# A change to a kernel

A Trainium2 kernel in raw Bass. Each change is traced through the code before it is run; then its result is given, and at the end why.

## The inputs

From the reference program:

~~~python
D_MODEL = 2048
BATCH = 1
SEQ = 512
DEPTH = 1
DEC_BATCH = 8
DEC_SEQ = 16
PAST_LEN = 1024
CHUNK = 64
HEAD_DIM = 128
H_FOX = 8
H_BAND = 8
W_FOX = H_FOX * HEAD_DIM
W_BAND = H_BAND * HEAD_DIM
LEFT_CHUNKS = 8
BAND_CHUNKS = LEFT_CHUNKS + 1
BAND_WINDOW = LEFT_CHUNKS * CHUNK
REL_MAX = 128
Q_BLOCK = 128
N_KEYS = 128
N_EXPERTS = N_KEYS * N_KEYS
PEER_HEADS = 8
PEER_TOPK = 16
PEER_QDIM = 256
PEER_HALF = PEER_QDIM // 2
PEER_BLOCK = 128
EPS = 1e-6
FORGET_BIAS = 3.0
ADA_SCALE = 0.5
C_IN = 3 * W_FOX + H_FOX + 3 * W_BAND + 2 * D_MODEL
kernel_name = 'fox_band_peer_adaln_streaming_step'
_drawn_inputs = setup_inputs
def setup_inputs(seed: int = 0) -> dict:
    key = jax.random.key(seed)
    ks = jax.random.split(key, 24)
    nrm = lambda k, shape, s: jax.random.normal(k, shape, jnp.float32) * s
    band_len = min(BAND_WINDOW, PAST_LEN)
    return {
        'x_prompt': nrm(ks[0], (BATCH, SEQ, D_MODEL), 1.0),
        'x_sample': nrm(ks[1], (DEC_BATCH, DEC_SEQ, D_MODEL), 1.0),
        'c_prompt': nrm(ks[2], (BATCH, D_MODEL), 1.0),
        'c_sample': nrm(ks[3], (DEC_BATCH, D_MODEL), 1.0),
        'cache_fox_k': nrm(ks[4], (DEPTH, DEC_BATCH, PAST_LEN, H_FOX, HEAD_DIM), 1.0),
        'cache_fox_v': nrm(ks[5], (DEPTH, DEC_BATCH, PAST_LEN, H_FOX, HEAD_DIM), 1.0),
        'cache_fox_logf': jax.nn.log_sigmoid(FORGET_BIAS + nrm(ks[6], (DEPTH, DEC_BATCH, PAST_LEN, H_FOX), 1.0)),
        'cache_band_k': nrm(ks[7], (DEPTH, DEC_BATCH, band_len, H_BAND, HEAD_DIM), 1.0),
        'cache_band_v': nrm(ks[8], (DEPTH, DEC_BATCH, band_len, H_BAND, HEAD_DIM), 1.0),
        'w_ada': nrm(ks[9], (DEPTH, D_MODEL, 6 * D_MODEL), ADA_SCALE * D_MODEL ** -0.5),
        'b_ada': nrm(ks[10], (DEPTH, 6 * D_MODEL), 0.01),
        'norm_mix': 1.0 + nrm(ks[11], (DEPTH, D_MODEL), 0.01),
        'norm_ffn': 1.0 + nrm(ks[12], (DEPTH, D_MODEL), 0.01),
        'w_in': nrm(ks[13], (DEPTH, D_MODEL, C_IN), D_MODEL ** -0.5),
        'b_forget': FORGET_BIAS + nrm(ks[14], (DEPTH, H_FOX), 0.5),
        'rel_bias': nrm(ks[15], (DEPTH, H_BAND, 2 * REL_MAX + 1), 0.5),
        'w_branch_fox': nrm(ks[16], (DEPTH, W_FOX, D_MODEL), W_FOX ** -0.5),
        'w_branch_band': nrm(ks[17], (DEPTH, W_BAND, D_MODEL), W_BAND ** -0.5),
        'w_out': nrm(ks[18], (DEPTH, D_MODEL, D_MODEL), D_MODEL ** -0.5),
        'w_query': nrm(ks[19], (DEPTH, D_MODEL, PEER_HEADS * PEER_QDIM), D_MODEL ** -0.5),
        'sub_keys': nrm(ks[20], (DEPTH, PEER_HEADS, 2, N_KEYS, PEER_HALF), PEER_HALF ** -0.5),
        'expert_u': nrm(ks[21], (DEPTH, N_EXPERTS, D_MODEL), D_MODEL ** -0.5),
        'expert_v': nrm(ks[22], (DEPTH, N_EXPERTS, D_MODEL), 1.0),
        'norm_final': 1.0 + nrm(ks[23], (D_MODEL,), 0.01),
    }
def setup_inputs(seed=0):
    import zlib
    import numpy as np
    out = dict(_drawn_inputs(seed))
    spreads = {}
    factors = {'cache_fox_logf': 13.344,
     'cache_band_k': 2.686,
     'norm_mix': 5.972,
     'norm_ffn': 11.108,
     'rel_bias': 2.801,
     'norm_final': 33.128}
    for name, (base, spread) in spreads.items():
        noise = np.random.default_rng([zlib.crc32(name.encode()), seed]).standard_normal(out[name].shape)
        drawn = base * np.exp(spread * noise) if base else spread * noise
        out[name] = __import__('jax').numpy.asarray(drawn.astype(out[name].dtype))
    for name, factor in factors.items():
        out[name] = (out[name] * factor).astype(out[name].dtype)
    return out
~~~

## The kernel

This version passes the check below. Parts that the changes do not touch are left out, as marked.

~~~python
from contextlib import ExitStack
import numpy as np
import concourse.bass as bass
from concourse import mybir
F32 = mybir.dt.float32
F32R = mybir.dt.float32r
U32 = mybir.dt.uint32
ALU = mybir.AluOpType
ACT = mybir.ActivationFunctionType
AX = mybir.AxisListType
P = 128
D = 2048
DC = D // P
TP = 512
NB, TS = 8, 16
T = TP + NB * TS
TT = T // P
HALF = T // 2
KT = 8
NC9 = 1 + NB
H = 8
HD = 128
PAST = 1024
# ... lines 24 to 31 left out
NKEY = 128
TOPK = 16
GROUP = 8
NGROUP = NKEY // GROUP
GB = 32
NGB = T // GB
RAW, SPLIT = 4, 2
class Chip:
    def __init__(self, nc, ctx):
# ... lines 41 to 49 left out
        self.ident = self.sb("ident", [P, P], F32)
# ... lines 51 to 55 left out
        self.scores = ctx.enter_context(nc.psum_tensor("scores", [P, 3 * 512], F32))
        rest = ctx.enter_context(nc.psum_tensor("rest", [P, 5 * 512], F32))
        self.bank = [self.scores[:, b * 512:(b + 1) * 512] for b in range(3)]
# ... lines 59 to 73 left out
def first_then_loop(eng, count, step):
    step(0, True)
    with eng.Fori(1, count) as i:
        step(i, False)
# ... lines 78 to 104 left out
def build_ada(c, w_ada, b_ada, cond):
# ... lines 106 to 109 left out
    with ExitStack() as tmp:
# ... lines 111 to 118 left out
        turned, read_out = c.sem("ada_turned"), c.sem("ada_read_out")
# ... lines 120 to 182 left out
def build_norm(c, name, x_dram, gain, scale_row, shift_row, out_dram=None):
    nc = c.nc
    with ExitStack() as tmp:
# ... lines 186 to 191 left out
        sem = {n: c.sem(f"{name}_{n}") for n in
               ("gain_in", "squared", "summed", "sum_done", "var", "root", "rstd_ready", "mult_ready",
                "normed", "affine", "sample_a", "sample", "hi", "lo", "out_used")}
        x_in = [c.sem(f"{name}_x_in{q}") for q in range(4)]
        stored = [c.sem(f"{name}_stored{b}") for b in range(2)]
# ... lines 197 to 285 left out
class WeightStream:
# ... lines 287 to 294 left out
        self.used = c.sem(f"{name}_used")
# ... lines 296 to 302 left out
    def divide(self, pool, count):
        pool.sem_inc(self.split, RAW)
        pool.sem_inc(self.used, SPLIT)
        with pool.Fori(0, count // RAW) as i:
            for s in range(RAW):
                n = i * RAW + s
                pool.wait_ge(self.loaded[s], i * 16 + 16)
                pool.wait_ge(self.used, n + 1)
# ... lines 311 to 315 left out
    def multiply(self, pe, n, slot, out, x_hi, x_lo, k0, start, stop, chunk_ready=None):
# ... lines 317 to 325 left out
        mm.then_inc(self.used, 1)
def build_projection(c, w_heads, w_forget, b_forget, proj, logf):
    nc = c.nc
    NM = 6 * H
    with ExitStack() as tmp:
# ... lines 331 to 339 left out
        stored = [c.sem(f"proj_stored{b}") for b in range(2)]
        forget, fstep, fact, fstored = c.sem("forget_product"), c.sem("forget_step"), c.sem("forget_act"), c.sem("forget_stored")
        out = [c.halves(0), c.halves(2)]
        with nc.Block() as block:
# ... lines 344 to 372 left out
            def _(act):
# ... lines 374 to 378 left out
                def evacuate(i, first):
                    for b in range(2):
                        m = i * 2 + b
                        act.wait_ge(ws.used, m * 2 + (2 + SPLIT))
                        if not first:
                            act.wait_ge(stored[b], i * 16)
                        act.activation(stage[:, b, 0:HALF], out[b][0], ACT.Copy).then_inc(half0, 1)
                        act.wait_ge(half0, m + 3)
                        act.wait_ge(half1, m + 3)
                        act.dma_start(proj[m], stage[:, b, :]).then_inc(stored[b], 16)
                first_then_loop(act, NM // 2, evacuate)
                for b in range(2):
                    act.wait_ge(stored[b], 16 * (NM // 2))
            @block.vector
            def _(dve):
# ... lines 394 to 408 left out
                def evacuate(i, first):
                    for b in range(2):
                        dve.wait_ge(ws.used, (i * 2 + b) * 2 + (2 + SPLIT))
                        if not first:
                            dve.wait_ge(stored[b], i * 16)
                        dve.tensor_copy(stage[:, b, HALF:T], out[b][1]).then_inc(half1, 1)
                first_then_loop(dve, NM // 2, evacuate)
def build_forget_sums(c, logf, cache_logf, negf_p, negf_s):
    nc = c.nc
    NK = PAST // P
    with ExitStack() as tmp:
# ... lines 420 to 426 left out
        summed, copied, stored = c.sem("forget_summed"), c.sem("negf_copied"), c.sem("negf_stored")
        with nc.Block() as block:
# ... lines 429 to 435 left out
            def _(sp):
                sp.dma_start(lp[:], logf[0:TP].rearrange("(t p) h -> p t h", p=P)).then_inc(small_in, 16)
                sp.dma_start(ls[:], cache_logf).then_inc(small_in, 16)
                sp.dma_start(ln[:], logf[TP:T].rearrange("(b i) h -> i b h", i=TS)).then_inc(small_in, 16)
                sp.wait_ge(copied, 2)
                sp.dma_start(negf_p, out_p[:]).then_inc(stored, 16)
                sp.dma_start(negf_s, out_s[:]).then_inc(stored, 16)
                sp.wait_ge(stored, 32)
            @block.tensor
            def _(pe):
                pe.wait_ge(small_in, 48)
                pe.wait_ge(made, 1)
                for k in reversed(range(TP // P)):
                    mm = pe.matmul(c.bank[3][0:H, k * P:TP], lp[:, k, :], triangle[:, 0:TP - k * P],
                                   start=(k == TP // P - 1), stop=(k == 0), skip_group_check=True)
                mm.then_inc(summed, 1)
                pe.matmul(c.bank[2][0:NB * H, 0:TS], ln[:].rearrange("i b h -> i (b h)"), triangle[0:TS, 0:TS],
                          start=True, stop=False, skip_group_check=True)
                for k in reversed(range(NK)):
                    for b, end in enumerate((512, 1024, PAST + TS)):
                        at = max(k * P, b * 512)
                        if at < end:
                            mm = pe.matmul(c.bank[b][0:NB * H, at - b * 512:end - b * 512], ls[:, k, :],
                                           triangle[:, at - k * P:end - k * P],
                                           start=(b < 2 and k == 4 * b + 3), stop=(k == 0), skip_group_check=True)
                mm.then_inc(summed, 1)
            @block.vector
            def _(dve):
# ... lines 464 to 466 left out
                for b in range(2):
                    dve.tensor_copy(out_s[:, b * 512:(b + 1) * 512], c.bank[b][0:NB * H, :])
                dve.tensor_copy(out_s[:, PAST:PAST + TS], c.bank[2][0:NB * H, 0:TS]).then_inc(copied, 1)
def build_prompt_attention(c, name, proj, base, yt, negf_p=None, rel=None):
    nc = c.nc
    NQ = TP // P
    with ExitStack() as tmp:
        qkv = c.sb(f"{name}_qkv", [P, 2, 3, TP], F32, tmp)
        q = c.sb(f"{name}_q", [P, 2, TP], F32, tmp)
        v = c.sb(f"{name}_v", [P, NQ, P], F32, tmp)
        prob = c.sb(f"{name}_prob", [P, NQ, TP], F32, tmp)
        prob_t = c.sb(f"{name}_prob_t", [P, NQ, TP], F32, tmp)
        stat = c.sb(f"{name}_stat", [P, 3, NQ], F32, tmp)
        y = c.sb(f"{name}_y", [P, 2, TP], F32, tmp)
        if rel is None:
            bias = c.sb(f"{name}_bias", [1, H * TP], F32, tmp)
        else:
            bias = c.sb(f"{name}_bias", [P, H, TP], F32, tmp)
        sem = {n: c.sem(f"{name}_{n}") for n in
               ("bias_in", "bias_ready", "q", "v_turned", "v", "scores", "maxed", "exped", "recip", "prob",
                "turned", "prob_t", "y_product", "y")}
        loaded = [c.sem(f"{name}_loaded{b}") for b in range(2)]
        stored = [c.sem(f"{name}_stored{b}") for b in range(2)]
        with nc.Block() as block:
            @block.sync
            def _(sp):
                if rel is None:
                    sp.dma_start(bias[:], negf_p.rearrange("h t -> (h t)").unsqueeze(0)).then_inc(sem["bias_in"], 16)
                else:
                    row = rel.shape[1]
                    sp.dma_start(bias[:], bass.AP(tensor=rel.tensor, offset=rel.offset + RPAD - (TP - P - REL) - (P - 1),
                                                  ap=[[1, P], [row, H], [1, TP]])).then_inc(sem["bias_in"], 16)
# ... lines 499 to 505 stand in the diff
            if rel is not None:
                @block.gpsimd
                def _(pool):
                    pool.wait_ge(sem["bias_in"], 16)
                    pool.memset(bias[P // 2:P, :, TP - P // 2:TP], NEG).then_inc(sem["bias_ready"], 1)
            @block.tensor
            def _(pe):
                if rel is None:
                    pe.wait_ge(sem["bias_in"], 16)
                else:
                    pe.wait_ge(sem["bias_ready"], 1)
                def head(i, first):
# ... lines 518 to 528 stand in the diff
                            if not (first and b == 0):
                                pe.wait_ge(sem["exped"], (h - 1) * NQ + (t + 1))
                            out = c.bank[t][:, 0:n]
                            if rel is None:
                                pe.matmul(c.bank[t][:, t * P:n], c.ident[:], c.causal[:], start=True, stop=False,
                                          skip_group_check=True)
                            pe.matmul(out, q[:, b, t * P:(t + 1) * P], qkv[:, b, 1, 0:n], start=(rel is not None), stop=False,
                                      skip_group_check=True)
                            if rel is None:
                                mm = pe.matmul(out, c.ones[0:1, :], bias[0:1, bass.ds(h * TP, n)], start=False, stop=True,
                                               skip_group_check=True)
# ... lines 540 to 545 stand in the diff
                            if not (first and b == 0 and t < 2):
                                pe.wait_ge(sem["prob_t"], r - 1)
# ... lines 548 to 571 stand in the diff
                            if not (first and b == 0):
# ... lines 573 to 578 stand in the diff
                                           c.bank[5 + t % 2][:, 0:(t + 1) * P].rearrange("p (k q) -> p k q", q=P),
                                           ACT.Copy).then_inc(sem["prob_t"], 1)
                first_then_loop(act, H // 2, head)
            @block.vector
            def _(dve):
                def head(i, first):
# ... lines 585 to 592 stand in the diff
                            dve.tensor_reduce(stat[:, 0, t:t + 1], c.bank[t][:, 0:(t + 1) * P], AX.X, ALU.max,
                                              negate=True).then_inc(sem["maxed"], 1)
                        for t in range(NQ):
                            r = h * NQ + t
                            dve.wait_ge(sem["exped"], r + 1)
                            dve.reciprocal(stat[:, 2, t:t + 1], stat[:, 1, t:t + 1]).then_inc(sem["recip"], 1)
# ... lines 599 to 609 stand in the diff
                    for b in range(2):
                        pool.wait_ge(sem["y"], i * 2 + (b + 1))
                        pool.dma_start(yt[i * 2 + b, :, 0:TP], y[:, b]).then_inc(stored[b], 16)
                for b in range(2):
                    pool.wait_ge(stored[b], 16 * (H // 2))
def build_sample_attention(c, name, proj, base, yt, past, k_cache, v_cache, negf_s=None, rel=None):
    nc = c.nc
    L = past + TS
    NK = past // P
    NT = H * past // 2048
    HT = H // NT
    KV = NK // NT
    NBK = past // 512
    with ExitStack() as tmp:
        k_ring = c.sb(f"{name}_k_ring", [P, NT, HT, past], F32, tmp)
        v_ring = c.acc[:].rearrange("p k t -> p (k t)")[:, 0:NT * 2048].rearrange(
            "p (s b n) -> p s b n", s=NT, b=KV)
        new = c.sb(f"{name}_new", [P, 3, H, P], F32, tmp)
        q_pad = c.sb(f"{name}_q_pad", [P, H, P + TS], F32, tmp)
        k_new = c.sb(f"{name}_k_new", [P, H, TS], F32, tmp)
        v_new = c.sb(f"{name}_v_new", [P, H, TS], F32, tmp)
        v_rows = c.sb(f"{name}_v_rows", [TS, H * HD], F32, tmp)
        prob = c.sb(f"{name}_prob", [P, L], F32, tmp)
        prob_t = c.sb(f"{name}_prob_t", [P, NK + 1, P], F32, tmp)
        stat = c.sb(f"{name}_stat", [P, 3], F32, tmp)
        o_rows = c.sb(f"{name}_o_rows", [TS, H * HD], F32, tmp)
        y = c.sb(f"{name}_y", [P, H, P], F32, tmp)
        if rel is None:
            bias = c.sb(f"{name}_bias", [H, L], F32, tmp)
# ... lines 639 to 646 stand in the diff
        s_bank = lambda j: c.bank[j]
        with nc.Block() as block:
            @block.sync
            def _(sp):
                for j in range(3):
                    sp.dma_start(new[:, j], proj[base + j * H:base + (j + 1) * H, :, TP:T].rearrange(
                        "h p t -> p h t")).then_inc(sem["new_in"], 16)
                if rel is not None:
                    row = rel.shape[1]
                    for h in range(H):
                        sp.dma_start(bias[(H - 1 - h) * TS:(H - h) * TS, :],
                                     bass.AP(tensor=rel.tensor, offset=rel.offset + h * row + RPAD - (past - REL) - (TS - 1),
                                             ap=[[1, TS], [1, L]])).then_inc(sem["bias_in"], 16)
                def load(b, first):
                    if rel is None:
                        if not first:
                            sp.wait_ge(sem["scores"], b)
                        sp.dma_start(bias[:], negf_s[b]).then_inc(sem["bias_in"], 16)
                    for s in range(NT):
                        if not first:
                            sp.wait_ge(sem["k_used"], b * NT + (s + 1 - NT))
                        sp.dma_start(k_ring[:, s].rearrange("p h n -> p (h n)"), k_cache[b * NT + s]).then_inc(k_in[s], 16)
                    for s in range(NT):
                        if not first:
                            sp.wait_ge(sem["v_used"], b * NT + (s + 1 - NT))
                        sp.dma_start(v_ring[:, s].rearrange("p b n -> p (b n)"), v_cache[b * NT + s]).then_inc(v_in[s], 16)
                first_then_loop(sp, NB, load)
                sp.wait_ge(sem["y"], NB)
                sp.dma_start(yt[:, :, TP:T].rearrange("h p t -> p h t"), y[:]).then_inc(sem["stored"], 16)
                sp.wait_ge(sem["stored"], 16)
            @block.gpsimd
            def _(pool):
                pool.memset(q_pad[:], 0.0).then_inc(sem["zeroed"], 1)
            @block.tensor
            def _(pe):
                if rel is not None:
# ... lines 683 to 691 stand in the diff
                            h = s * HT + hh
                            for j in range(NBK):
                                mm = pe.matmul(s_bank(j)[:], q_flat[:, h * P:(h + 1) * P],
                                               k_ring[:, s, hh, j * 512:(j + 1) * 512], start=(h == 0), stop=False,
                                               skip_group_check=True)
                            pe.matmul(s_bank(NBK)[:, 0:TS], q_flat[:, h * P:(h + 1) * P], k_new[:, h, :],
                                      start=(h == 0), stop=False, skip_group_check=True)
                        mm.then_inc(sem["k_used"], 1)
                    if rel is None:
                        pe.wait_ge(sem["bias_in"], b * 16 + 16)
                    rows = c.head_rows[:].rearrange("k h i -> k (h i)") if rel is None else c.flip[:]
                    for j in range(NBK):
                        pe.matmul(s_bank(j)[:], rows, bias[:, j * 512:(j + 1) * 512], start=False, stop=True, skip_group_check=True)
                    mm = pe.matmul(s_bank(NBK)[:, 0:TS], rows, bias[:, past:L], start=False, stop=(rel is not None),
                                   skip_group_check=True)
                    if rel is None:
# ... lines 708 to 713 stand in the diff
                        mm = pe.transpose(c.bank[3 + k // 4][:, (k % 4) * P:(k % 4 + 1) * P], prob[:, k * P:(k + 1) * P], c.ident[:])
# ... lines 715 to 722 stand in the diff
                            out = c.bank[6 + h // 4][0:TS, (h % 4) * HD:(h % 4 + 1) * HD]
                            if k < NK:
# ... lines 725 to 734 stand in the diff
                        mm = pe.transpose(c.bank[5][:, P + h * TS:P + (h + 1) * TS], o_rows[:, h * HD:(h + 1) * HD],
# ... lines 736 to 754 stand in the diff
                                       ACT.Copy).then_inc(sem["prob_t"], 1)
                    act.wait_ge(sem["turned"], b * (NBK + 1) + (NBK + 1))
                    act.activation(prob_t[0:TS, NK, :], c.bank[5][0:TS, 0:P], ACT.Copy).then_inc(sem["prob_t"], 1)
                first_then_loop(act, NB, sequence)
            @block.vector
# ... lines 760 to 784 stand in the diff
        self.sample = c.sb(f"{name}_sample", [P, NB, TS], F32, tmp)
        self.scaled, self.added = c.sem(f"{name}_scaled"), c.sem(f"{name}_added")
    def add(self, dve, n, m, out):
        c, gate = self.c, lambda lo, hi: self.c.ada[:, m + self.row * DC, lo:hi]
        tail = out[1][:, TP - HALF:HALF].rearrange("p (b i) -> p b i", i=TS)
        acc_tail = c.acc[:, m, TP:T].rearrange("p (b i) -> p b i", i=TS)
        dve.wait_ge(self.added, n + 2)
        dve.tensor_tensor(self.sample[:], tail, gate(1, NC9).unsqueeze(2).broadcast_to([P, NB, TS]),
                          ALU.mult).then_inc(self.scaled, 1)
        dve.scalar_tensor_tensor(out=c.acc[:, m, 0:HALF], in0=out[0], scalar=gate(0, 1),
                                 in1=c.acc[:, m, 0:HALF], op0=ALU.mult, op1=ALU.add)
        dve.scalar_tensor_tensor(out=c.acc[:, m, HALF:TP], in0=out[1][:, 0:TP - HALF], scalar=gate(0, 1),
                                 in1=c.acc[:, m, HALF:TP], op0=ALU.mult, op1=ALU.add)
        dve.wait_ge(self.scaled, n + 1)
        dve.tensor_tensor(acc_tail, acc_tail, self.sample[:], ALU.add).then_inc(self.added, 1)
def build_merge(c, name, tiles, yt, first_branch):
    nc = c.nc
    with ExitStack() as tmp:
# ... lines 803 to 807 left out
        hi, lo, gate, scaled, merged = (c.sem(f"{name}_{n}") for n in ("hi", "lo", "gate", "scaled", "merged"))
        with nc.Block() as block:
# ... lines 810 to 816 left out
            def _(act):
                def split(h):
                    act.wait_ge(y_in[h % 2], 16 * (h // 2 + 1))
                    act.activation(y_hi[:, h], work[:, h % 2], ACT.Copy).then_inc(hi, 1)
# ... lines 821 to 828 left out
                with act.Fori(0, DC // 2) as i:
                    for b in range(2):
                        m = i * 2 + b
                        act.wait_ge(ws.used, m * 3 + (3 + SPLIT))
                        act.wait_ge(merged, m + 1)
                        for j in range(2):
                            act.activation(work[:, b, j * HALF:(j + 1) * HALF], c.halves(4 * b + 2)[j],
                                           ACT.Sigmoid).then_inc(gate, 1)
# ... lines 837 to 852 left out
            def _(dve):
# ... lines 854 to 857 left out
                with dve.Fori(0, DC // 2) as i:
                    for b in range(2):
                        m = i * 2 + b
                        dve.wait_ge(gate, m * 2 + 2)
                        out = c.halves(4 * b)
                        for j in range(2):
                            at = slice(j * HALF, (j + 1) * HALF)
# ... lines 865 to 872 left out
def build_output(c, tiles, x_dram):
    nc = c.nc
    with ExitStack() as tmp:
# ... lines 876 to 879 left out
        with nc.Block() as block:
# ... lines 881 to 887 left out
            def _(act):
                for k in range(DC):
                    act.activation(c.act_hi[:, k], c.acc[:, k], ACT.Copy).then_inc(hi, 1)
# ... lines 891 to 903 left out
            def _(dve):
# ... lines 905 to 910 left out
                with dve.Fori(0, DC // 2) as i:
                    for b in range(2):
                        m = i * 2 + b
                        dve.wait_ge(ws.used, m * 2 + (2 + SPLIT))
                        res.add(dve, m, m, c.halves(2 * b))
def build_retrieval(c, tiles, sub_keys, key1_t, key2_t, gate_t):
    nc = c.nc
    NHD = H // 2
    with ExitStack() as tmp:
# ... lines 920 to 923 left out
        rest = c.sb("scores_rest", [P, TT, 2, NKEY], F32, tmp)
# ... lines 925 to 939 left out
        step, expd, turned = c.sem("topk_step"), c.sem("gate_exp"), c.sem("found_turned")
        gate_ready = c.sem("gate_t_ready")
        STEPS = 21
        with nc.Block() as block:
# ... lines 944 to 951 left out
            def _(pe):
# ... lines 953 to 972 left out
                for j in range(3):
                    for t in range(TT):
                        mm = pe.transpose(c.bank[2 * j + t // 4][:, (t % 4) * P:(t % 4 + 1) * P], found[j][:, t, :], c.ident[:])
                    mm.then_inc(turned, 1)
            @block.scalar
            def _(act):
                def evacuate(m, b, first):
                    act.wait_ge(ws.used, m * 2 + (2 + SPLIT))
                    if not first:
                        act.wait_ge(scored, m - 1)
                    for j in range(2):
                        act.activation(query[:, b, j * HALF:(j + 1) * HALF], c.halves(2 * b)[j],
                                       ACT.Copy).then_inc(query_ready, 1)
                def keep(m, hb, side):
                    act.wait_ge(scored, m + 1)
                    act.activation(score[:, hb, 0:4, side, :], c.bank[4][:].rearrange("p (t n) -> p t n", n=NKEY), ACT.Copy)
                    act.activation(score[:, hb, 4, side, :], c.bank[5][:, 0:NKEY], ACT.Copy).then_inc(score_ready, 1)
# ... lines 990 to 1011 left out
            def _(dve):
# ... lines 1013 to 1016 left out
                def head(h, hb):
# ... lines 1018 to 1072 left out
                    for s in range(2):
# ... lines 1074 to 1080 left out
                        dve.tensor_reduce(found[s][:, :, bass.ds(h * TOPK, TOPK)], cand[:], AX.X, ALU.add).then_inc(step, 1)
# ... lines 1082 to 1091 left out
                for j, out in enumerate((key1_t, key2_t, gate_t)):
                    dve.wait_ge(turned, j + 1)
# ... lines 1094 to 1097 left out
def build_gates(c, key1_t, key2_t, gate_t, gates):
    nc = c.nc
    Q = 4
    NQ = GB // Q
    SLOTS = 2
    with ExitStack() as tmp:
# ... lines 1104 to 1110 left out
        sel, both, gated, product, kept = (c.sem(f"gates_{n}") for n in ("sel", "both", "gated", "product", "kept"))
        stored = [c.sem(f"gates_stored{b}") for b in range(2)]
        with nc.Block() as block:
            @block.gpsimd
            def _(pool):
                with pool.Fori(0, T // Q // SLOTS) as i:
                    for s in range(SLOTS):
                        n = i * SLOTS + s
                        pool.wait_ge(sel, n + 1)
                        pool.tensor_tensor(wide_hi[s][:], second[s][:],
                                           gate_hi[:, bass.ds(n * Q, Q)].bitcast(F32).unsqueeze(2).broadcast_to([P, Q, NKEY]),
                                           ALU.mult).then_inc(gated, 1)
# ... lines 1123 to 1140 left out
            def _(pe):
                with pe.Fori(0, T // Q // SLOTS) as i:
                    for s in range(SLOTS):
                        n = i * SLOTS + s
                        pe.wait_ge(both, n + 1)
                        pe.wait_ge(gated, n + 1)
                        pe.wait_ge(kept, n + 1)
# ... lines 1148 to 1153 left out
            def _(act):
                def batches(i, first):
                    for b in range(2):
                        if not first:
                            act.wait_ge(stored[b], i * 16)
                        with act.Fori(0, NQ // SLOTS) as q:
                            for s in range(SLOTS):
                                n = (i * 2 + b) * NQ + (q * SLOTS + s)
                                act.wait_ge(product, n + (1 + SLOTS))
                                act.activation(gbuf[:, b, :, bass.ds((q * SLOTS + s) * Q, Q)].rearrange("p c t -> p t c"),
                                               c.bank[s][:].rearrange("p (t c) -> p t c", c=NKEY), ACT.Copy).then_inc(kept, 1)
                act.sem_inc(kept, SLOTS)
                first_then_loop(act, NGB // 2, batches)
            @block.sync
            def _(sp):
                with sp.Fori(0, NGB // 2) as i:
                    for b in range(2):
                        sp.wait_ge(kept, (i * 2 + b) * NQ + (NQ + SLOTS))
                        sp.dma_start(gates[i * 2 + b], gbuf[:, b]).then_inc(stored[b], 16)
                for b in range(2):
                    sp.wait_ge(stored[b], 16 * (NGB // 2))
def build_experts(c, tiles, gates):
    nc = c.nc
    NU = 2 * GROUP
    NV = DC
    with ExitStack() as tmp:
        ws = WeightStream(c, tmp, "expert")
        res = Residual(c, tmp, "expert_res", 5)
        w_hi = c.sb("gated_act_hi", [P, GROUP, T], F32R, tmp)
        w_lo = c.sb("gated_act_lo", [P, GROUP, T], F32R, tmp)
        gate = c.sb("gate_chunk", [P, 2, T], F32, tmp)
        hidden = c.sb("hidden", [P, T], F32, tmp)
        gate_in = [c.sem(f"expert_gate_in{b}") for b in range(2)]
        gelu, gated, hi, lo = (c.sem(f"expert_{n}") for n in ("gelu", "gated", "hi", "lo"))
        with nc.Block() as block:
            @block.sync
# ... lines 1190 to 1200 stand in the diff
            @block.gpsimd
            def _(pool):
                ws.divide(pool, NGROUP * (NU + NV))
            @block.tensor
            def _(pe):
                with pe.Fori(0, NGROUP) as g:
                    with pe.Fori(0, GROUP // 2) as i:
                        for b in range(2):
                            j = i * 2 + b
                            pe.wait_ge(gelu, (g * GROUP + j) * 2 + 2)
                            for kh in range(2):
                                ws.multiply(pe, g * (NU + NV) + j * 2 + kh, kh, c.halves(2 * b), c.act_hi, c.act_lo,
                                            kh * KT, kh == 0, kh == 1)
                    pe.wait_ge(lo, g * GROUP + (GROUP + 1))
                    own_instruction(c, pe)
                    with pe.Fori(0, NV // 2) as i:
                        for b in range(2):
                            m = i * 2 + b
                            pe.wait_ge(res.added, g * NV + m + 1)
                            ws.multiply(pe, g * (NU + NV) + (m + NU), b, c.halves(4 + 2 * b), w_hi, w_lo, 0, True, True)
            @block.scalar
            def _(act):
                act.sem_inc(gelu, 4)
                with act.Fori(0, NGROUP) as g:
                    with act.Fori(0, GROUP // 2) as i:
# ... lines 1226 to 1231 stand in the diff
                                act.activation(hidden[:, h * HALF:(h + 1) * HALF], c.halves(2 * b)[h],
                                               ACT.Gelu).then_inc(gelu, 1)
                            act.wait_ge(gated, n + 3)
                            act.activation(w_hi[:, j], hidden[:], ACT.Copy).then_inc(hi, 1)
            @block.vector
            def _(dve):
                dve.sem_inc(gated, 2)
                dve.sem_inc(lo, 1)
                dve.sem_inc(res.added, 2)
                with dve.Fori(0, NGROUP) as g:
                    with dve.Fori(0, GROUP // 2) as i:
                        for b in range(2):
                            j = i * 2 + b
                            n = g * GROUP + j
                            dve.wait_ge(gelu, n * 2 + (2 + 4))
                            dve.wait_ge(gate_in[b], (g * (GROUP // 2) + i) * 16 + 16)
                            dve.tensor_tensor(hidden[:], hidden[:], gate[:, b], ALU.mult).then_inc(gated, 1)
                            dve.wait_ge(hi, n + 1)
                            dve.tensor_tensor(w_lo[:, j], hidden[:], w_hi[:, j].bitcast(F32), ALU.subtract).then_inc(lo, 1)
                    with dve.Fori(0, NV // 2) as i:
                        for b in range(2):
                            m = i * 2 + b
                            dve.wait_ge(ws.used, g * (NU + NV) + m + (NU + 1 + SPLIT))
# ... lines 1255 to 1260 left out
def lay_out(a):
    feature_major = lambda v: np.ascontiguousarray(v.reshape(-1, P).T)
    chunked = lambda v: np.ascontiguousarray(v.T.reshape(DC, P, -1))
    x = np.concatenate([a["x_prompt"][0], a["x_sample"].reshape(NB * TS, D)])
    cond = np.concatenate([a["c_prompt"], a["c_sample"]])
    w_in = a["w_in"][0]
    f0, f1 = 3 * H * HD, 3 * H * HD + H
    g0 = f1 + 3 * H * HD
    gates = [tiles_of(w_in[:, g0 + r * D:g0 + (r + 1) * D]).reshape(DC, 2, P, KT * P) for r in range(2)]
    branches = [tiles_of(a[n][0]).reshape(DC, 1, P, KT * P) for n in ("w_branch_fox", "w_branch_band")]
    return {
# ... lines 1272 to 1280 left out
        "cache_logf": np.ascontiguousarray(a["cache_fox_logf"][0].reshape(NB, PAST // P, P, H).transpose(
            2, 1, 0, 3)).reshape(P, PAST // P, NB * H),
        "fox_k": np.ascontiguousarray(a["cache_fox_k"][0].reshape(NB, PAST, 4, 2, HD).transpose(
            0, 2, 4, 3, 1)).reshape(NB * 4, P, 2048),
# ... lines 1285 to 1304 left out
def build(nc, inp, proj, logf, y_out):
# ... lines 1306 to 1308 left out
    gates = nc.dram_tensor("gate_matrix", [NGB, P, NKEY, GB], F32, kind="Internal").ap()
# ... lines 1310 to 1369 left out
~~~

## The check

Each version is built for the chip and then run in the instruction-level simulator with its race detector on. The run must end, and the outputs must be finite and agree with the reference within bounds. A version can fail by a data race, a semaphore race, a deadlock, NaN or inf, wrong values, a read of memory that it has not written, or a refusal by the build. The simulator fills memory that was never written with NaN and refuses most reads of bytes that still belong to an earlier tile.

## Change 1, to the kernel above

~~~diff
--- before.py
+++ after.py
@@ -499,7 +499,7 @@
                 def load(i, first):
                     for b in range(2):
                         if not first:
-                            sp.wait_ge(sem["y_product"], i * 2 + (b - 1))
+                            sp.wait_ge(sem["turned"], (i * 2 + (b - 2)) * NQ + NQ)
                         for j in range(3):
                             sp.dma_start(qkv[:, b, j], proj[i * 2 + (base + j * H + b), :, 0:TP]).then_inc(loaded[b], 16)
                 first_then_loop(sp, H // 2, load)
@@ -518,11 +518,6 @@
                     for b in range(2):
                         h = i * 2 + b
                         pe.wait_ge(loaded[b], i * 48 + 48)
-                        if not (first and b == 0):
-                            pe.wait_ge(sem["v"], h)
-                        for k in range(NQ):
-                            mm = pe.transpose(c.bank[4][:, k * P:(k + 1) * P], qkv[:, b, 2, k * P:(k + 1) * P], c.ident[:])
-                        mm.then_inc(sem["v_turned"], 1)
                         pe.wait_ge(sem["q"], h + 1)
                         for t in range(NQ):
                             n = (t + 1) * P
@@ -540,6 +535,11 @@
                             else:
                                 mm = pe.matmul(out, c.flip[:], bias[:, h, TP - n:TP], start=False, stop=True, skip_group_check=True)
                             mm.then_inc(sem["scores"], 1)
+                        if not (first and b == 0):
+                            values(h - 1, not (first and b == 1))
+                        for k in range(NQ):
+                            mm = pe.transpose(c.bank[4][:, k * P:(k + 1) * P], qkv[:, b, 2, k * P:(k + 1) * P], c.ident[:])
+                        mm.then_inc(sem["v_turned"], 1)
                         for t in range(NQ):
                             r = h * NQ + t
                             pe.wait_ge(sem["prob"], r + 1)
@@ -548,24 +548,22 @@
                             for k in range(t + 1):
                                 mm = pe.transpose(c.bank[5 + t % 2][:, k * P:(k + 1) * P], prob[:, t, k * P:(k + 1) * P], c.ident[:])
                             mm.then_inc(sem["turned"], 1)
-                        pe.wait_ge(sem["prob_t"], h * NQ + NQ)
-                        pe.wait_ge(sem["v"], h + 1)
-                        if not (first and b == 0):
-                            pe.wait_ge(sem["y"], h)
-                        for k in reversed(range(NQ)):
-                            mm = pe.matmul(c.bank[7][:, k * P:TP], v[:, k, :], prob_t[:, k, k * P:TP],
-                                           start=(k == NQ - 1), stop=(k == 0), skip_group_check=True)
-                        mm.then_inc(sem["y_product"], 1)
+                def values(h, used):
+                    pe.wait_ge(sem["prob_t"], h * NQ + NQ)
+                    pe.wait_ge(sem["v"], h + 1)
+                    if used:
+                        pe.wait_ge(sem["y"], h)
+                    for k in reversed(range(NQ)):
+                        mm = pe.matmul(c.bank[7][:, k * P:TP], v[:, k, :], prob_t[:, k, k * P:TP],
+                                       start=(k == NQ - 1), stop=(k == 0), skip_group_check=True)
+                    mm.then_inc(sem["y_product"], 1)
                 first_then_loop(pe, H // 2, head)
+                values(H - 1, True)
             @block.scalar
             def _(act):
                 def head(i, first):
                     for b in range(2):
                         h = i * 2 + b
-                        act.wait_ge(sem["v_turned"], h + 1)
-                        if not (first and b == 0):
-                            act.wait_ge(sem["y_product"], h)
-                        act.activation(v[:], c.bank[4][:].rearrange("p (k d) -> p k d", d=P), ACT.Copy).then_inc(sem["v"], 1)
                         for t in range(NQ):
                             r = h * NQ + t
                             act.wait_ge(sem["maxed"], r + 1)
@@ -573,6 +571,8 @@
                                 act.wait_ge(sem["turned"], r - (NQ - 1))
                             act.activation(prob[:, t, 0:(t + 1) * P], c.bank[t][:, 0:(t + 1) * P], ACT.Exp,
                                            bias=stat[:, 0, t:t + 1], accum_out=stat[:, 1, t:t + 1]).then_inc(sem["exped"], 1)
+                        act.wait_ge(sem["v_turned"], h + 1)
+                        act.activation(v[:], c.bank[4][:].rearrange("p (k d) -> p k d", d=P), ACT.Copy).then_inc(sem["v"], 1)
                         for t in range(NQ):
                             act.wait_ge(sem["turned"], h * NQ + (t + 1))
                             act.activation(prob_t[:, 0:t + 1, t * P:(t + 1) * P],
@@ -585,8 +585,6 @@
                     for b in range(2):
                         h = i * 2 + b
                         dve.wait_ge(loaded[b], i * 48 + 48)
-                        if not first:
-                            dve.wait_ge(sem["y_product"], h - 1)
                         dve.tensor_scalar(q[:, b], qkv[:, b, 0], QK_SCALE, None, ALU.mult).then_inc(sem["q"], 1)
                         for t in range(NQ):
                             dve.wait_ge(sem["scores"], h * NQ + (t + 1))
@@ -599,11 +597,20 @@
                             dve.wait_ge(sem["recip"], r + 1)
                             dve.tensor_scalar(prob[:, t, 0:(t + 1) * P], prob[:, t, 0:(t + 1) * P], stat[:, 2, t:t + 1],
                                               None, ALU.mult).then_inc(sem["prob"], 1)
-                        dve.wait_ge(sem["y_product"], h + 1)
-                        if not first:
-                            dve.wait_ge(stored[b], i * 16)
-                        dve.tensor_copy(y[:, b], c.bank[7][:]).then_inc(sem["y"], 1)
-                first_then_loop(dve, H // 2, head)
+                        if b == 1:
+                            keep(h - 1, 0, i)
+                        elif not first:
+                            keep(h - 1, 1, i - 1)
+                def keep(h, b, stores):
+                    dve.wait_ge(sem["y_product"], h + 1)
+                    if not (isinstance(stores, int) and stores == 0):
+                        dve.wait_ge(stored[b], stores * 16)
+                    dve.tensor_copy(y[:, b], c.bank[7][:]).then_inc(sem["y"], 1)
+                head(0, True)
+                head(1, False)
+                with dve.Fori(2, H // 2) as i:
+                    head(i, False)
+                keep(H - 1, 1, H // 2 - 1)
             @block.gpsimd
             def _(pool):
                 with pool.Fori(0, H // 2) as i:
@@ -639,8 +646,8 @@
         else:
             bias = c.sb(f"{name}_bias", [P, L], F32, tmp)
         sem = {n: c.sem(f"{name}_{n}") for n in
-               ("new_in", "bias_in", "zeroed", "picked", "k_used", "v_used", "v_turned", "v_rows", "scores", "maxed",
-                "exped", "recip", "prob", "turned", "prob_t", "o_product", "o_rows", "o_turned", "y", "stored")}
+               ("new_in", "bias_in", "zeroed", "picked", "k_used", "v_used", "v_turned", "v_rows", "v_rows_used", "scores", "maxed",
+                "exped", "recip", "prob", "turned", "prob_t", "o_rows", "o_turned", "y", "stored")}
         k_in = [c.sem(f"{name}_k_in{s}") for s in range(NT)]
         v_in = [c.sem(f"{name}_v_in{s}") for s in range(NT)]
         q_flat = q_pad[:].rearrange("p h n -> p (h n)")
@@ -683,9 +690,6 @@
                     pe.wait_ge(sem["bias_in"], 16 * H)
                 def sequence(b, first):
                     pe.wait_ge(sem["picked"], b * 3 + 3)
-                    for h in range(H):
-                        mm = pe.transpose(c.bank[3 + h // 4][0:TS, (h % 4) * HD:(h % 4 + 1) * HD], v_new[:, h, :], c.ident[:])
-                    mm.then_inc(sem["v_turned"], 1)
                     for s in range(NT):
                         pe.wait_ge(k_in[s], b * 16 + 16)
                         for hh in range(HT):
@@ -708,6 +712,13 @@
                         mm = pe.matmul(s_bank(NBK)[:, 0:TS], c.query_rows[:].rearrange("k h i -> k (h i)"),
                                        c.causal[0:TS, 0:TS], start=False, stop=True, skip_group_check=True)
                     mm.then_inc(sem["scores"], 1)
+                    if not first:
+                        pe.wait_ge(sem["prob_t"], b * (NBK + 1))
+                    for h in range(H):
+                        mm = pe.transpose(c.bank[3 + h // 4][0:TS, (h % 4) * HD:(h % 4 + 1) * HD], v_new[:, h, :], c.ident[:])
+                    mm.then_inc(sem["v_turned"], 1)
+                    if not first:
+                        values(b - 1)
                     pe.wait_ge(sem["prob"], b + 1)
                     pe.wait_ge(sem["v_rows"], b + 1)
                     for k in range(NK):
@@ -715,8 +726,10 @@
                         if k % 4 == 3:
                             mm.then_inc(sem["turned"], 1)
                     pe.transpose(c.bank[5][0:TS, 0:P], prob[:, past:L], c.ident[:]).then_inc(sem["turned"], 1)
-                    pe.wait_ge(sem["prob_t"], (b + 1) * (NBK + 1))
-                    for k in range(NK + 1):
+                    if not first:
+                        turn_back(b - 1)
+                def values(b):
+                    for n, k in enumerate([NK, *range(NK)]):
                         if k < NK and k % KV == 0:
                             pe.wait_ge(v_in[k // KV], b * 16 + 16)
                         for h in range(H):
@@ -725,10 +738,12 @@
                                 lhs, rhs = prob_t[:, k, h * TS:(h + 1) * TS], v_ring[:, k // KV, k % KV, h * HD:(h + 1) * HD]
                             else:
                                 lhs, rhs = prob_t[0:TS, k, h * TS:(h + 1) * TS], v_rows[:, h * HD:(h + 1) * HD]
-                            mm = pe.matmul(out, lhs, rhs, start=(k == 0 and h % 4 == 0), stop=(k == NK), skip_group_check=True)
-                        if k < NK and k % KV == KV - 1:
+                            mm = pe.matmul(out, lhs, rhs, start=(n == 0 and h % 4 == 0), stop=(n == NK), skip_group_check=True)
+                        if k == NK:
+                            mm.then_inc(sem["v_rows_used"], 1)
+                        elif k % KV == KV - 1:
                             mm.then_inc(sem["v_used"], 1)
-                    mm.then_inc(sem["o_product"], 1)
+                def turn_back(b):
                     pe.wait_ge(sem["o_rows"], b + 1)
                     own_instruction(c, pe)
                     for h in range(H):
@@ -736,19 +751,22 @@
                                           c.ident[0:TS, 0:TS])
                     mm.then_inc(sem["o_turned"], 1)
                 first_then_loop(pe, NB, sequence)
+                pe.wait_ge(sem["prob_t"], NB * (NBK + 1))
+                values(NB - 1)
+                turn_back(NB - 1)
             @block.scalar
             def _(act):
                 def sequence(b, first):
-                    act.wait_ge(sem["v_turned"], b + 1)
-                    if not first:
-                        act.wait_ge(sem["o_product"], b)
-                    act.activation(v_rows[:, 0:512], c.bank[3][0:TS, :], ACT.Copy)
-                    act.activation(v_rows[:, 512:1024], c.bank[4][0:TS, :], ACT.Copy).then_inc(sem["v_rows"], 1)
                     act.wait_ge(sem["maxed"], b + 1)
                     if not first:
                         act.wait_ge(sem["turned"], b * (NBK + 1))
                     act.activation(prob[:], c.scores[:, 0:L], ACT.Exp, bias=stat[:, 0:1],
                                    accum_out=stat[:, 1:2]).then_inc(sem["exped"], 1)
+                    act.wait_ge(sem["v_turned"], b + 1)
+                    if not first:
+                        act.wait_ge(sem["v_rows_used"], b)
+                    act.activation(v_rows[:, 0:512], c.bank[3][0:TS, :], ACT.Copy)
+                    act.activation(v_rows[:, 512:1024], c.bank[4][0:TS, :], ACT.Copy).then_inc(sem["v_rows"], 1)
                     for j in range(NBK):
                         act.wait_ge(sem["turned"], b * (NBK + 1) + (j + 1))
                         act.activation(prob_t[:, 4 * j:4 * j + 4, :].rearrange("p k q -> p (k q)"), c.bank[3 + j][:],
@@ -760,25 +778,41 @@
             def _(dve):
                 dve.wait_ge(sem["new_in"], 48)
                 dve.wait_ge(sem["zeroed"], 1)
-                def sequence(b, first):
+                def pick(b, first):
                     if not first:
-                        dve.wait_ge(sem["scores"], b)
+                        dve.wait_ge(sem["v_turned"], b)
                     at = bass.ds(b * TS, TS)
                     dve.tensor_scalar(q_pad[:, :, 0:TS], new[:, 0, :, at], QK_SCALE, None, ALU.mult).then_inc(sem["picked"], 1)
                     dve.tensor_copy(k_new[:], new[:, 1, :, at]).then_inc(sem["picked"], 1)
                     dve.tensor_copy(v_new[:], new[:, 2, :, at]).then_inc(sem["picked"], 1)
+                def softmax(b):
                     dve.wait_ge(sem["scores"], b + 1)
                     dve.tensor_reduce(stat[:, 0:1], c.scores[:, 0:L], AX.X, ALU.max, negate=True).then_inc(sem["maxed"], 1)
                     dve.wait_ge(sem["exped"], b + 1)
                     dve.reciprocal(stat[:, 2:3], stat[:, 1:2]).then_inc(sem["recip"], 1)
                     dve.wait_ge(sem["recip"], b + 1)
                     dve.tensor_scalar(prob[:], prob[:], stat[:, 2:3], None, ALU.mult).then_inc(sem["prob"], 1)
-                    dve.wait_ge(sem["o_product"], b + 1)
+                def rows_of(b):
+                    dve.wait_ge(sem["v_used"], b * NT + NT)
                     dve.tensor_copy(o_rows[:, 0:512], c.bank[6][0:TS, :])
                     dve.tensor_copy(o_rows[:, 512:1024], c.bank[7][0:TS, :]).then_inc(sem["o_rows"], 1)
+                def keep(b):
                     dve.wait_ge(sem["o_turned"], b + 1)
-                    dve.tensor_copy(y[:, :, at], c.bank[5][:, P:P + H * TS].rearrange("p (h i) -> p h i", i=TS)).then_inc(sem["y"], 1)
-                first_then_loop(dve, NB, sequence)
+                    dve.tensor_copy(y[:, :, bass.ds(b * TS, TS)],
+                                    c.bank[5][:, P:P + H * TS].rearrange("p (h i) -> p h i", i=TS)).then_inc(sem["y"], 1)
+                pick(0, True)
+                softmax(0)
+                pick(1, False)
+                softmax(1)
+                rows_of(0)
+                with dve.Fori(2, NB) as b:
+                    pick(b, False)
+                    keep(b - 2)
+                    softmax(b)
+                    rows_of(b - 1)
+                keep(NB - 2)
+                rows_of(NB - 1)
+                keep(NB - 1)
 class Residual:
     def __init__(self, c, tmp, name, row):
         self.c, self.row = c, row
@@ -1190,11 +1224,6 @@
             def _(sp):
                 with sp.Fori(0, NGROUP) as g:
                     with sp.Fori(0, NU // RAW) as i:
-                        for b in range(2):
-                            n = g * GROUP + (i * 2 + b)
-                            sp.wait_ge(gated, n + 1)
-                            sp.dma_start(gate[:, b].rearrange("p (q t) -> p q t", t=GB),
-                                         gates[:, :, n, :].rearrange("q p t -> p q t")).then_inc(gate_in[b], 16)
                         ws.load_four(sp, tiles, g * (NU + NV) + i * RAW)
                     with sp.Fori(0, NV // RAW) as i:
                         ws.load_four(sp, tiles, g * (NU + NV) + (i * RAW + NU))
@@ -1226,6 +1255,9 @@
                         for b in range(2):
                             j = i * 2 + b
                             n = g * GROUP + j
+                            act.wait_ge(gated, n + 1)
+                            act.dma_start(gate[:, b].rearrange("p (q t) -> p q t", t=GB),
+                                          gates[:, :, n, :].rearrange("q p t -> p q t")).then_inc(gate_in[b], 16)
                             act.wait_ge(ws.used, g * (NU + NV) + j * 2 + (2 + SPLIT))
                             act.wait_ge(lo, n + 1)
                             for h in range(2):
~~~

### Trace

1. Hunks in order.
- Prompt `load`: SP's reuse wait goes from `y_product` to `turned`; touches `qkv[:, b]`.
- Prompt PE: V transposes (bank 4) move behind the scores. `values(h - 1)` (bank 7, `v`, `prob_t`) is deferred one head.
- Prompt ACT: the copy into `v` moves behind the exps.
- Prompt DVE: the `y_product` wait before `q` goes. `keep` (bank 7 to `y`) is deferred, and the loop is peeled to two heads-pairs plus `Fori(2, 4)`.
- Sample semaphores: `o_product` goes, `v_rows_used` comes.
- Sample PE: V transposes (banks 3, 4) come after the scores; `values` (banks 6, 7) and `turn_back` (bank 5) are deferred one sequence; key-block order becomes `[NK, 0..NK-1]`.
- Sample ACT: the `v_rows` copy moves after the exp.
- Sample DVE: split into `pick`, `softmax`, `rows_of`, `keep`.
- Experts: the gate DMA moves from SP to ACT's queue.

2. Prompt `qkv` and `q`. For i=1, b=0, SP waits `turned >= (2-2)*4+4 = 4`, so head 0 is turned. PE issues head 0's scores and V transposes before those turns, and matmuls complete in program order by the Trainium skill's TensorE page. DVE's read of `qkv[:, 0, 0]` was awaited through `sem["q"]`. Does DVE now overwrite `q[:, b]` too early? It waits `loaded[b] >= i*48+48`, and those loads follow SP's wait, so head h-2's scores are finished. At i=3, b=1 the wait is `(7-2)*4+4 = 24`, head 5. The removed DVE wait is covered.

3. Prompt bank 4, `v`, `prob_t`. PE at head 1: scores, `values(0, False)` with `prob_t >= 4` and `v >= 1`, then transposes into bank 4. The `v >= 1` wait orders ACT's read of head 0's bank 4. ACT rewrites `v` only after `v_turned >= 2`, behind `values(0)` on PE, and rewrites `prob_t` only after head 1's `turned`, also behind it. Reordering ACT makes no cycle: exps need scores, which precede the V transposes on PE.

4. Prompt bank 7 and `y`. `values(1, True)` at head 2 waits `y >= 1`; DVE's `keep(0, 0, 0)` ran at the end of head 1. DVE counts: `keep(1, 1, 0)` skips the store wait; `keep(2, 0, 1)` waits `stored[0] >= 16`; at i=2 `keep(3, 1, 1)` waits `stored[1] >= 16`; at the end `keep(7, 1, 3)` waits 48, the three earlier stores of slot 1. Final `values(7, True)` waits `y >= 7`, reached by `keep(6, 0, 3)` inside head 7. All are reachable, since Pool stores as soon as `y` rises.

5. Sample score banks 0-2 and picked tiles. PE's sequence b waits `picked >= b*3+3`. DVE does `pick(b)` only after `softmax(b-1)`, which has read the maximum and waited `exped >= b`, so both readers are done. `pick(b)` waits `v_turned >= b`, an increment behind the scores on PE, so `q_pad`, `k_new` and `v_new` are free. That closes.

6. Sample `values`. For fox NK=8, NT=4, KV=2. The first block is k=8 with `start` at h=0 and h=4, clearing banks 6 and 7; later heads find clear bits at other columns. The last is k=7, n=8, `stop=True`, and its `v_used` increment is the fourth of that sequence. `rows_of(0)` waits 4, `rows_of(7)` waits 32: complete sums. Could `values(b)` overwrite banks 6, 7 before `rows_of(b-1)`? `turn_back(b-1)` waits `o_rows >= b` earlier on PE, so no.

7. `v_rows` and ring waits. ACT at b=1 waits `v_turned >= 2` and `v_rows_used >= 1`; PE supplies both before its own `v_rows >= 2`. SP issues all K loads of sequence b before blocking on V slots, so PE can finish scores b and reach `values(b-1)`. No cycle. V transposes into banks 3, 4 wait `prob_t >= b*(NBK+1)`, so ACT has finished those banks.

8. `o_rows` and the DVE/PE side of bank 5. `rows_of(b-1)` follows `keep(b-2)`, which waits `o_turned >= b-1`, so the previous `o_rows` has been read. Sequence b's tail transpose into bank 5 waits `prob >= b+1`, and `keep(b-2)` precedes `softmax(b)` on DVE, so that pair is ordered. At the end, `turn_back(7)` waits `o_rows >= 8`, after `keep(6)`.

9. Bank 5 between PE and ACT. PE in sequence b: `pe.transpose(c.bank[5][0:TS, 0:P], ...)` increments `turned`, then `turn_back(b - 1)` follows at once, writing `c.bank[5][:, P + h * TS:...]`. ACT reads `c.bank[5][0:TS, 0:P]` after that same `turned`. Is the read finished before `turn_back` writes? The old code had `pe.wait_ge(sem["prob_t"], (b + 1) * (NBK + 1))` between them; it was removed from here and now stands in the next sequence.

The remaining wait is `o_rows >= b`. For fox b=1 that is `rows_of(0)`: DVE reaches it after `softmax(1)` and `v_used >= 4`. Neither needs ACT's `prob_t` copies 4 to 6. So `o_rows` can be 1 while ACT still copies bank 3 or 4, with its bank 5 read pending. `own_instruction`'s body is left out; its printed arguments name no semaphore, though its body cannot be read. On the printed lines nothing orders the two.

10. Does disjointness save it? Columns are 0..127 for ACT and 128..255 for PE, so no byte is shared and the values alone would survive an orderly memory. The partitions are 0..15 against all 128, sharing quadrant 0. The Trainium skill's PSUM page says that two engines on one bank and quadrant at once raise a collision even at disjoint columns, and that colliding reads mostly return wrong data. Timing favours overlap: ACT must copy two 512-column banks before its bank 5 copy, while PE has only short transposes to finish.

11. A second pair follows. DVE's `keep(b-1)` reads bank 5 after `o_turned >= b`. Its preceding `pick(b+1)` waits `v_turned >= b+1`, met earlier in sequence b. ACT's tail read of sequence b is again unordered with it, read against read in quadrant 0. The band call has NBK=1 and the same shape.

12. Experts. ACT waits `gated >= n+1`; with the seed of 2, that means gate multiply n-2 is done, so `gate[:, b]` is free. DVE's `gate_in[b]` target `(g*4+i)*16+16` counts one DMA per slot use. ACT issues gate n before it waits `gated >= n+3`, so no cycle arises. DVE consumes every DMA before the block ends.

13. Forecast. Counts, deadlocks and byte-level reuse close. What remains is PE's `turn_back(b - 1)` write into bank 5 beside ACT's tail read there, first possible in fox sequence 1, then the DVE/ACT read pair. That is a PSUM bank conflict, expected to stop the run as a data race; the doubt is whether the checker flags disjoint columns of one bank.

Verdict before the run: it fails with a data race (chance of passing: 35 in 100).

### Result

The version failed with a data race.

~~~text
PsumBankConflict: PSUM bank conflict (core 0): PE WRITE(rest) and the earlier Activation READ(rest) both use PSUM bank 5, partitions 0-31, and nothing orders them: the earlier instruction is Activation instruction #304 and engine PE is only synchronized with Activation instructions through #301.
Prior Instruction I-3379 : ACT Activation wait:S[fox_sample_turned]>=R[Activation_tmp_3376] out=[dt.float32@fox_sample_prob_t_set+1024:[[1152, 16], [1, 128]]] in=[dt.float32@rest_set+1024:[[2560, 16], [1, 128]], 0, 1, 0] func=ActivationFunctionType.Copy  update:S[fox_sample_prob_t]++1
Current Instruction I-3242 :  PE Matmult out=[dt.float32@rest_set+1152:[[2560, 128], [1, 16]]] in=[dt.float32@ident_set:[[128, 16], [1, 16]], dt.float32@fox_sample_o_rows_set:[[1024, 16], [1, 128]]] start_tensor_calc=True stop_tensor_calc=True is_transpose=True tile_size=(32, 128) tile_position=(0, 0) 
~~~

## Trying a fix

Step 9 found this pair: in `fox_sample`, `turn_back(b - 1)` is the PE write to bank 5, partitions 0-31, and ACT #304 is the tail read, while PE is synchronized only through #301. A `prob_t` wait before `turn_back` also orders step 11's DVE read.

~~~diff
--- before.py
+++ after.py
@@ -728,4 +728,5 @@
                     pe.transpose(c.bank[5][0:TS, 0:P], prob[:, past:L], c.ident[:]).then_inc(sem["turned"], 1)
                     if not first:
+                        pe.wait_ge(sem["prob_t"], (b + 1) * (NBK + 1))
                         turn_back(b - 1)
                 def values(b):
~~~

The new wait needs only ACT's copies of sequence b, whose `turned` increments PE has already issued, so it should close no cycle. `o_turned` then follows ACT's tail read, which orders `keep(b - 1)` behind it in both sample calls. The last `turn_back` already has its wait. The remaining risk is a second fault in a later block, such as the moved gate DMA, or in the body of `own_instruction`, which is left out. Chance of passing: 88 in 100.

The patched version passed the check.

The run confirms that the `prob_t` wait closes the reported pair; the patched version was not run on a chip. It cures the fault. It gives up the overlap of `turn_back(b - 1)` with ACT's `prob_t` copies of sequence b, but keeps the deferral. From sequence 1 on, the next sequence's wait `prob_t >= b * (NBK + 1)` is thereby met already. The moved gate DMA passed only with the rest.

## Why change 1 failed

The deciding rule, stated by the Trainium skill's PSUM page, goes by bank and 32-partition quadrant, not by bytes. Before the change, `pe.wait_ge(sem["prob_t"], (b + 1) * (NBK + 1))` stood between the tail transpose and the output transposes into the same bank.

A chip would be harmed where the accesses overlap: that page gives `PSUM_COLLISION` and mostly wrong data for the reader.

The trace in hindsight. Step 9 decided it, and step 10 gave the rule of bank and quadrant. Step 10's remark that PE has only short transposes to finish is false: PE also waits for `o_rows`, which DVE raises only after `softmax(b)` and its two 512-column copies of banks 6 and 7. The verdict does not rest on it, since no order follows from timing. The recount agrees on 4 and 24 for `turned`, 48 for `stored`, 4 and 32 for `v_used`, and copies 4 to 6 in sequence 1.

Step 9 had to leave open the body of `own_instruction`, which is left out; the message settles that it gives no order against ACT. The result also settles step 13's doubt: disjoint columns are flagged.

Step 11's second pair, DVE's read in `keep` beside ACT's tail read, follows from the printed lines but was never reported, since the failing run stopped at the first pair. In the patched version `o_turned` comes after PE's new wait, so that pair is ordered too. The band call showed no conflict once patched; its own case of the fault was not run separately.

To carry over. When PE work is deferred past the wait that used to precede it, list every PSUM bank the moved block writes and find what orders those writes, directly or through another engine, against every other engine's reads and writes of that bank and quadrant, even in other columns.
